# A change to a kernel

A Trainium2 kernel in Tile for eight cores. Each change is traced through the code before it is run; then its result is given, and at the end why.

## The inputs

From the reference program:

~~~python
D_MODEL = 1024
BATCH = 1
SEQ = 256
DEPTH = 2
ATTN_HEADS = 8
ATTN_HEAD_DIM = 128
ATTN_WIDTH = ATTN_HEADS * ATTN_HEAD_DIM
MOBA_BLOCK = 256
MOBA_TOPK = 3
MOBA_QUERY_BLOCK = 32
SSM_HEADS = 16
SSM_HEAD_DIM = 64
SSM_WIDTH = SSM_HEADS * SSM_HEAD_DIM
SSM_GROUPS = 2
SSM_STATE = 128
SSM_CONV = 4
SSM_CHUNK = 128
SSM_CONV_CH = SSM_WIDTH + 2 * SSM_GROUPS * SSM_STATE
SGU_GROUPS = 8
SGU_GROUP_DIM = 128
SGU_WIDTH = SGU_GROUPS * SGU_GROUP_DIM
SGU_CHUNK = 128
N_BRANCHES = 3
FFN_HIDDEN = 2816
NORM_EPS = 1e-6
IN_SIZES = (ATTN_WIDTH, ATTN_WIDTH, ATTN_WIDTH, SSM_WIDTH, SSM_CONV_CH, SSM_HEADS,
            SGU_WIDTH, SGU_WIDTH, N_BRANCHES * D_MODEL)
IN_COLS = sum(IN_SIZES)
kernel_name = "hybrid_moba_ssd_gmlp_macaron_block"
F32 = jnp.float32
~~~

The reference program's inputs, by name, type and shape, before any split over the cores:

~~~text
x: bfloat16 [1, 256, 1024]
ffn1_pre_g: bfloat16 [2, 1024]
ffn1_w_gu: bfloat16 [2, 1024, 5632]
ffn1_w_down: bfloat16 [2, 2816, 1024]
ffn1_post_g: bfloat16 [2, 1024]
mix_pre_g: bfloat16 [2, 1024]
w_in: bfloat16 [2, 1024, 10768]
conv_w: bfloat16 [2, 4, 1536]
conv_b: bfloat16 [2, 1536]
dt_bias: bfloat16 [2, 16]
a_log: bfloat16 [2, 16]
d_skip: bfloat16 [2, 16]
ssm_norm_g: bfloat16 [2, 1024]
sgu_ln_g: bfloat16 [2, 1024]
sgu_ln_b: bfloat16 [2, 1024]
sgu_w: bfloat16 [2, 8, 128, 128]
sgu_b: bfloat16 [2, 8, 128]
p_attn: bfloat16 [2, 1024, 1024]
p_ssm: bfloat16 [2, 1024, 1024]
p_sgu: bfloat16 [2, 1024, 1024]
w_out: bfloat16 [2, 1024, 1024]
mix_post_g: bfloat16 [2, 1024]
ffn2_pre_g: bfloat16 [2, 1024]
ffn2_w_gu: bfloat16 [2, 1024, 5632]
ffn2_w_down: bfloat16 [2, 2816, 1024]
ffn2_post_g: bfloat16 [2, 1024]
~~~

## The kernel

This version passes the check below. Parts that the changes do not touch are left out, as marked.

~~~python
import ml_dtypes
import numpy as np
from concourse import mybir
from concourse import bass
BF = mybir.dt.bfloat16
F32 = mybir.dt.float32
I32 = mybir.dt.int32
AF = mybir.ActivationFunctionType
ALU = mybir.AluOpType
AX = mybir.AxisListType
ENG = mybir.EngineType
DEP = mybir.DependencyInfo(mybir.DependencyClass.Sync, mybir.DependencyReason.DATA)
C8 = ("core_a", "core_b", "hbm")
G8 = [list(range(8))]
L = 2
HID = 352
# ... lines 17 to 22 stand in the diff
RA, RB, RC = 0.3814957815201432, -3.313318205610174, 4.934562195494963
EPS_HI = 0.0010223388671875
EPS_LO = 1024 * 1e-6 - EPS_HI
def input_shard_spec():
    cols = (None, None, C8)
    rows = (None, C8, None)
    return {
        "ffn1_w_down": rows, "ffn2_w_down": rows, "w_out": rows,
        "p_attn": cols, "p_ssm": cols, "p_sgu": cols,
# ... lines 32 to 35 left out
def _const_tables():
    i = np.arange(128)
    ident = np.eye(128)
    upper = (i[:, None] <= i[None, :]).astype(np.float64)
    mask = np.where(i[:, None] <= i[None, :], 0.0, NEG)
    sel = (i[:, None] % 16 == np.arange(16)[None, :]).astype(np.float64)
    table = np.concatenate([upper, -upper, mask, mask, sel[:, :]], axis=1).astype(np.float32)
    ident = ident.astype(ml_dtypes.bfloat16)
    bias = np.zeros((8, 128, 256), np.float32)
    q, k = i[:, None], i[None, :]
    for h in range(8):
        s = 2.0 ** (-(h + 1.0))
# ... lines 48 to 53 stand in the diff
    grp = pid // 4
    table_np, bias_np, ident_np = _const_tables()
# ... lines 56 to 70 stand in the diff
        prm0 = wt.tile([16, 128], BF, name="prm0")
        prm = wt.tile([80, 128], BF, name="prm")
        SY.dma_start(out=xin[0][:], in_=xrow[:, 0, :])
        SY.dma_start(out=prm0[:], in_=ins["ffn1_pre_g"].rearrange("l (k p) -> (l k) p", p=128))
        SY.dma_start(out=ident[:], in_=ident_d[:, :])
# ... lines 76 to 82 stand in the diff
            for n, key in enumerate(gkeys[1:]):
# ... lines 84 to 101 stand in the diff
            src = ins[f"ffn{which}_w_gu"]
            for j in range(2):
                for q in range(2):
                    stream(f"wg{which}{l}", wg[:, 4 * q:4 * q + 4, j * HID:(j + 1) * HID],
                           src[l, 512 * q:512 * q + 512, bass.ds(pid * HID + j * 8 * HID, HID)].rearrange("(k p) n -> p k n", p=128), 1.1)
            dn = ins[f"ffn{which}_w_down"][l]
            V.memset(wd[0:32, 2, :], 0.0)
            stream(f"wd{which}{l}", wd[:, 0:2, :], dn[0:256, :].rearrange("(k p) n -> p k n", p=128), 1.6)
            stream(f"wd{which}{l}", wd[32:128, 2, :], dn[256:352, :], 0.6)
            return wg, wd, which, l
        def load_mix_params(l):
            d = {}
            cw = wt.tile([12, 128], BF, name=f"cw{l}")
            cb = wt.tile([1, 3, 128], BF, name=f"cb{l}")
            for s, off in enumerate([pid * 128, grp * 128 + 1024, grp * 128 + 1280]):
                SY.dma_start(out=cw[4 * s:4 * s + 4, :], in_=ins["conv_w"][l, :, bass.ds(off, 128)])
                SY.dma_start(out=cb[0:1, s, :], in_=ins["conv_b"][l:l + 1, bass.ds(off, 128)])
            d["cw"], d["cb"] = cw, cb
            small = wt.tile([128, 4], BF, name=f"small{l}")
            SY.dma_start(out=small[:, 0:2], in_=bc(ins["dt_bias"][l:l + 1, :], [128, 2]))
            SY.dma_start(out=small[:, 2:4], in_=bc(ins["a_log"][l:l + 1, :], [128, 2]))
            dg = wt.tile([3, 128], BF, name=f"dg{l}")
            SY.dma_start(out=dg[0:1, :].rearrange("o (h p) -> o h p", h=2),
                         in_=bc(ins["d_skip"][l:l + 1, :].rearrange("o (h u) -> o h u", u=1), [1, 2, 64]))
            SY.dma_start(out=dg[1:2, :], in_=ins["sgu_ln_g"][l:l + 1, :])
            SY.dma_start(out=dg[2:3, :], in_=ins["ssm_norm_g"][l:l + 1, :])
            bb = wt.tile([128, 128], BF, name=f"bb{l}")
            SY.dma_start(out=bb[:], in_=bc(ins["sgu_ln_b"][l:l + 1, :], [128, 128]))
# ... lines 130 to 135 left out
        def load_mix(l, d):
# ... lines 137 to 156 left out
            for key in ["p_attn", "p_ssm", "p_sgu"]:
                d[key] = wt.tile([128, 8, 128], BF, name=f"{key}{l}")
# ... lines 159 to 161 left out
        f1 = [None, None]
        f2 = [None, None]
        mx = [None, None]
        f1[0] = load_ffn(0, 1)
        release(1e9)
        load_tables()
        mx[0] = load_mix_params(0)
        bias = wt.tile([128, 256], F32, name="bias")
        SY.dma_start(out=bias[:], in_=bias_d[bass.ds(pid, 1), :, :].rearrange("o p n -> p (o n)"))
        load_mix(0, mx[0])
        release(3.0)
        mx[1] = load_mix_params(1)
        f2[0] = load_ffn(0, 2)
        f1[1] = load_ffn(1, 1)
        load_mix(1, mx[1])
        mask2 = wt.tile([128, 256], BF, name="mask2")
        V.tensor_copy(mask2[:], ctab[:, 256:512])
        sel = wt.tile([128, 16], BF, name="sel")
        V.tensor_copy(sel[:], ctab[:, 512:528])
        u01 = wt.tile([128, 128], BF, name="u01")
        V.tensor_copy(u01[:], upper)
        ones = wt.tile([128, 128], BF, name="ones")
        V.memset(ones[:], 1.0)
        epsr = wt.tile([1, 2, 16], BF, name="epsr")
        V.memset(epsr[:, 0, :], EPS_HI)
        V.memset(epsr[:, 1, :], EPS_LO)
        gT0 = wt.tile([128, 16], F32, name="gT0")
        gT = wt.tile([128, 80], F32, name="gT")
        gp0 = ps([128, 16], BF)
        T.transpose(gp0[:], prm0[:], ident[0:16, 0:16])
        V.tensor_scalar(gT0[:], gp0[:], 32.0 * RA, None, op0=ALU.mult)
        def other_gains():
            gps = ps([128, 80], BF)
            T.transpose(gps[:], prm[:], ident[0:80, 0:80])
            V.tensor_scalar(gT[:], gps[:], 32.0 * RA, None, op0=ALU.mult)
            for n in (1, 5):
# ... lines 198 to 242 stand in the diff
                T.transpose(tp[:, k, :], xn[:, 128 * k:128 * k + 128], ident[:])
            ev = sb.tile([128, 8, 128], BF, name="xT", tag=f"xT{h}", bufs=2)
            V.tensor_tensor(ev[:], tp[:], bc(gcol(0, 0).rearrange("p (k a) -> p k a", a=1), [128, 8, 128]), op=ALU.mult)
            xT[h] = ev
        def own_residual():
            tp = ps([128, 8, 32], BF)
            for k in range(8):
                T.transpose(tp[:, k, :], xown[:, 128 * k:128 * k + 128], ident[0:32, 0:32])
            for h in range(2):
# ... lines 252 to 266 stand in the diff
            for j in range(2):
                T.matmul(ss[:], ones[0:1, :], epsr[:, j, :], start=(j == 0), stop=False)
            for k in range(8):
# ... lines 270 to 276 stand in the diff
            sq = sb.tile([128, 8, 16], BF, name="sq", tag=f"sq{h}")
# ... lines 278 to 286 stand in the diff
            if gpre is None:
                V.tensor_tensor(xs[:], fg[:], hn[:], op=ALU.add)
            else:
                V.tensor_tensor(hn[:], fg[:], hn[:], op=ALU.add)
                sq2 = sb.tile([128, 8, 16], BF, name="sq2", tag=f"sq{h}")
# ... lines 292 to 341 stand in the diff
            T.transpose(cps[:], d["cw"][:], ident[0:12, 0:12])
            V.tensor_copy(cwT[:, 0:12], cps[:])
            cp2 = ps([128, 3], BF)
# ... lines 345 to 348 left out
            d["dcol"], d["gcol"], d["ncol"] = cwT[:, 12:13], cwT[:, 13:14], cwT[:, 14:15]
            diag = wt.tile([128, 3, 4, 128], BF, name=f"diag{l}")
# ... lines 351 to 354 left out
            nega = wt.tile([128, 2], F32, name=f"nega{l}")
            A.activation(nega[:], d["small"][:, 2:4], AF.Exp)
            V.tensor_scalar(nega[:], nega[:], -1.0, None, op0=ALU.mult)
            d["nega"] = nega
            wps = ps([128, 128], BF)
            T.transpose(wps[:], d["sgw"][:], ident[:])
            wsp = wt.tile([128, 128], BF, name=f"wsp{l}")
            V.tensor_tensor(wsp[:], wps[:], u01[:], op=ALU.mult)
            d["wsp"] = wsp
            kps = ps([128, 128])
            T.matmul(kps[:], d["bb"][:], wsp[:], start=True, stop=False)
            T.matmul(kps[:], ones[0:1, :], d["sgb"][:], start=False, stop=True)
            kk = wt.tile([128, 128], F32, name=f"kk{l}")
            V.tensor_scalar(kk[:], kps[:], 0.5, None, op0=ALU.mult)
            d["kk"] = kk
            xbc = wt.tile([128, 3, 259], BF, name=f"xbcs{l}")
            V.memset(xbc[:, :, 0:3], 0.0)
# ... lines 372 to 391 stand in the diff
            V.bn_aggr(st[:, 0:2], st6[:])
            V.scalar_tensor_tensor(st[:, 1:2], st[:, 0:1], st[:, 0:1], st[:, 1:2], op0=ALU.mult, op1=ALU.add)
# ... lines 394 to 400 stand in the diff
                for k in range(8):
# ... lines 402 to 419 stand in the diff
            V.tensor_tensor(z[:], z[:], th[:], op=ALU.subtract)
# ... lines 421 to 469 stand in the diff
            for e in range(2):
                T.matmul(sg[:, e, :], dtab[:, e, :], upper, start=False, stop=False)
            T.matmul(sg[:], ident[:], mask2[:].rearrange("p (h i) -> p h i", h=2), start=False, stop=True)
            E = sb.tile([128, 2, 128], F32, name="E", tag=f"E{h}")
            A.activation(E[:], sg[:], AF.Exp)
            if h == 1:
                ar = ps([128, 2, 128])
                for e in range(2):
                    T.matmul(ar[:, e, :], dtab[:, e, :], upper, start=True, stop=True)
                ea = sb.tile([128, 2, 128], F32, name="ea", tag="ea")
                A.activation(ea[:], ar[:], AF.Exp)
            xt_ = ps([128, 128], BF)
            T.transpose(xt_[:], cvx, ident[:])
            cbp = ps([128, 128])
            T.matmul(cbp[:], cvB, cvC, start=True, stop=True)
            if h == 1:
                cbo = ps([128, 128])
                T.matmul(cbo[:], d["cv0"][:, 1, :], cvC, start=True, stop=True)
# ... lines 488 to 513 stand in the diff
                T.matmul(o, xdt[:, e, :], wts[:, e, :], start=True, stop=(h == 0))
                if h == 1:
                    T.matmul(o, d["xde"][:, e, :], wto[:, e, :], start=False, stop=True)
            if h == 0:
# ... lines 518 to 548 stand in the diff
            ysa = sb.tile([128, 8, 65], F32, name="ysa", tag=f"ysa{h}")
# ... lines 550 to 618 stand in the diff
            for k in range(8):
                T.transpose(tp[:, k, :], xk(h, k), ident[:])
            ot = sb.tile([128, 1024], BF, name="ot", tag=f"part{h}")
# ... lines 622 to 625 stand in the diff
~~~

## The check

Each version is built for the chip and then run in the instruction-level simulator with its race detector on. The run must end, and the outputs must be finite and agree with the reference within bounds. A version can fail by a data race, a semaphore race, a deadlock, NaN or inf, wrong values, a read of memory that it has not written, or a refusal by the build. The simulator fills memory that was never written with NaN and refuses most reads of bytes that still belong to an earlier tile. Tile gives a tile its slot at its first write; tiles of one tag take their slots in the order in which the code first writes them, while other ready work may be reordered; a deadlock over slots is found when the kernel is built. The race detector takes semaphore waits and drains, with what follows from them, as order. Queue order serves between TensorE's matmuls and transposes, except in the row-tile case below; on another engine it does not order a compute instruction's write after an earlier compute instruction's read, whatever the distance. It also counts as data races, when nothing orders them, two engines on one PSUM bank and 32-partition quadrant, reads included; two matmuls from different row tiles of one tiling mode into one bank and quadrant; and two Pool instructions in which different Q7 cores both read or both write the same 16 partitions, the cores being counted from each operand's start partition. A wait on an engine's compute instruction covers its earlier compute instructions. Most reads of SBUF or PSUM bytes last written under another tensor's name are refused, padding included.

## Change 1, to the kernel above

~~~diff
--- before.py
+++ after.py
@@ -17,6 +17,7 @@
 NEG = -1.0e30
 EPS = 1e-6
 QS = 128.0 ** -0.5
+START = {"wg10": 7.0, "wd10": 11.0, "vvd0": 16.0, "xbc0": 20.0, "qk0": 24.0}
 GC1 = 0.7978845608028654
 GC2 = 0.035677408136300125
 MAGIC = 1597423007.0
@@ -48,6 +49,136 @@
         bias[h, :, 0:128] = -s * (128 + q - k)
         bias[h, :, 128:256] = np.where(q >= k, -s * (q - k), NEG)
     return table, bias, ident
+class Ref:
+    def __init__(self, tile, chain, shadow, dtype, region):
+        self.tile, self.chain, self.shadow, self.dtype, self.region = tile, chain, shadow, dtype, region
+    def _next(self, step, shadow, dtype=None, region=None):
+        return Ref(self.tile, self.chain + (step,), shadow, dtype or self.dtype, region or self.region)
+    def __getitem__(self, idx):
+        shadow = self.shadow[idx]
+        region = self.region
+        if region is None and not self.chain:
+            idx = idx if isinstance(idx, tuple) else (idx,)
+            region = []
+            for n, i in zip(self.shadow.shape, idx):
+                lo, hi = (i, i + 1) if isinstance(i, int) else i.indices(n)[:2]
+                region.append((lo, hi))
+            region = tuple(region)
+        return self._next(("__getitem__", (idx,), {}), shadow, region=region)
+    def rearrange(self, *a, **k):
+        return self._next(("rearrange", a, k), self.shadow)
+    def broadcast_to(self, shape):
+        return self._next(("broadcast_to", (shape,), {}), np.broadcast_to(np.zeros(1, np.int8), shape))
+    def bitcast(self, dt):
+        ratio = (4 if self.dtype == F32 else 2) / (2 if dt == BF else 4)
+        shape = list(self.shadow.shape)
+        shape[-1] = int(shape[-1] * ratio)
+        return self._next(("bitcast", (dt,), {}), np.broadcast_to(np.zeros(1, np.int8), shape), dtype=dt)
+    def resolve(self):
+        x = self.tile.resolve()
+        for name, a, k in self.chain:
+            x = getattr(x, name)(*a, **k)
+        return x
+class LazyTile(Ref):
+    def __init__(self, rec, make, shape, dtype, psum, prev):
+        super().__init__(self, (), np.broadcast_to(np.zeros(1, np.int8), shape), dtype, None)
+        self.make, self.psum, self.prev, self.real = make, psum, prev, None
+        self.accesses, self.stream, self.left = [], None, 0
+    def resolve(self):
+        if self.real is None:
+            self.real = self.make()
+        return self.real
+def _overlap(a, b):
+    if a is None or b is None:
+        return True
+    return all(x[0] < y[1] and y[0] < x[1] for x, y in zip(a, b))
+class Op:
+    pass
+class Recorder:
+    SEM = 0.13
+    def __init__(self):
+        self.ops, self.tags, self.floor, self.key = [], {}, 0.0, None
+    def tile(self, pool, shape, dtype, name, tag=None, bufs=1, psum=False):
+        prev = None
+        if not psum:
+            line = self.tags.setdefault((id(pool), tag or name), [])
+            prev = line[-bufs] if len(line) >= bufs else None
+        kw = dict(name=name)
+        if tag:
+            kw.update(tag=tag)
+            if not psum:
+                kw.update(bufs=bufs)
+        t = LazyTile(self, lambda: pool.tile(shape, dtype, **kw), shape, dtype, psum, prev)
+        if not psum:
+            line.append(t)
+        return t
+    def add(self, eng, fn, cost, reads, writes, extra=None):
+        op = Op()
+        op.eng, op.fn, op.cost, op.floor, op.key = eng, fn, cost, self.floor, self.key
+        op.preds, op.succs, op.tiles, op.extra, op.done = {}, [], set(), extra, False
+        self.key = None
+        for refs, is_write in ((reads, False), (writes, True)):
+            for r in refs:
+                t = r.tile
+                for o, region, wrote in t.accesses:
+                    if o is not op and (wrote or is_write) and _overlap(region, r.region):
+                        self._pred(op, o)
+                op.tiles.add(t)
+        for refs, is_write in ((reads, False), (writes, True)):
+            for r in refs:
+                r.tile.accesses.append((op, r.region, is_write))
+        self.ops.append(op)
+        return op
+    def _pred(self, op, o):
+        op.preds[o] = 0.0 if o.eng == op.eng == "PE" else self.SEM
+    def engine(self, eng, name):
+        return EngineProxy(self, eng, name)
+class EngineProxy:
+    def __init__(self, rec, eng, name):
+        self.rec, self.eng, self.name = rec, eng, name
+    def __getattr__(self, method):
+        def call(*a, **k):
+            names = ["out"] + [f"_{i}" for i in range(1, len(a))] if "out" not in k else [f"_{i}" for i in range(len(a))]
+            args = dict(zip(names, a))
+            args.update(k)
+            writes = [args[n] for n in ("out", "accum_out") if isinstance(args.get(n), Ref)]
+            reads = [v for n, v in args.items() if isinstance(v, Ref) and n not in ("out", "accum_out")]
+            if self.name == "PE" and method == "matmul" and not k.get("start", True):
+                pass
+            def issue():
+                f = getattr(self.eng, method)
+                f(*[v.resolve() if isinstance(v, Ref) else v for v in a],
+                  **{n: (v.resolve() if isinstance(v, Ref) else v) for n, v in k.items()})
+            out = args["out"]
+            big = [r for r in reads if not r.tile.psum] or [out]
+            n = out.shadow.size // out.shadow.shape[0]
+            if method == "tensor_reduce":
+                n = reads[0].shadow.size // 128
+            ops = self.rec.ops
+            if self.name == "PE":
+                fp32 = method == "matmul" and reads[0].dtype == F32
+                cost = max(0.025, n * 0.000516 * (4 if fp32 else 1))
+                last = ops[-1] if ops else None
+                if last is not None and last.eng == "PE" and last.out is out.tile and last.cost < 0.45 and self.rec.key is None \
+                        and last.floor == self.rec.floor:
+                    extra = self.rec.add("PE", issue, cost, reads, writes)
+                    ops.pop()
+                    for o, lat in extra.preds.items():
+                        if o is not last:
+                            last.preds[o] = lat
+                    for t in extra.tiles:
+                        t.accesses = [(last if o is extra else o, g, w) for o, g, w in t.accesses]
+                    last.tiles |= extra.tiles
+                    last.fns.append(issue)
+                    last.cost += cost
+                    return
+            elif self.name == "ACT":
+                cost = max(0.09, 0.05 + 0.00083 * n)
+            else:
+                cost = 0.065 + 0.00104 * n
+            op = self.rec.add(self.name, issue, cost, reads, writes)
+            op.fns, op.out = [issue], out.tile
+        return call
 def kernel(tc, ins, outs):
     nc = tc.nc
     pid = nc.sync.partition_id()
@@ -56,15 +187,27 @@
     table_d = nc.inline_tensor(table_np, name="const_table")
     ident_d = nc.inline_tensor(ident_np, name="ident")
     bias_d = nc.inline_tensor(bias_np, name="attn_bias")
-    V, A, T, SY = nc.vector, nc.scalar, nc.tensor, nc.sync
+    rec = Recorder()
+    V, A, T = rec.engine(nc.vector, "DVE"), rec.engine(nc.scalar, "ACT"), rec.engine(nc.tensor, "PE")
+    class SY:
+        @staticmethod
+        def dma_start(out, in_):
+            return nc.sync.dma_start(out=out.resolve() if isinstance(out, Ref) else out,
+                                     in_=in_.resolve() if isinstance(in_, Ref) else in_)
+    class Pool:
+        def __init__(self, pool):
+            self.pool = pool
+        def tile(self, shape, dtype, name, tag=None, bufs=1):
+            return rec.tile(self.pool, shape, dtype, name, tag, bufs)
     def bc(ap, shape):
         return ap.broadcast_to(shape)
-    with tc.sbuf_pool(name="wt", bufs=1) as wt, tc.sbuf_pool(name="act", bufs=1) as sb, \
+    with tc.sbuf_pool(name="wt", bufs=1) as wt_pool, tc.sbuf_pool(name="act", bufs=1) as sb_pool, \
             tc.psum_pool(name="psum", bufs=8) as pp:
-        A.preload_act_table_set("exp_and_others")
+        nc.scalar.preload_act_table_set("exp_and_others")
+        wt, sb = Pool(wt_pool), Pool(sb_pool)
         def ps(shape, dtype=F32, name="ps"):
-            return pp.tile(shape, dtype, name=name, tag="ps")
-        xin = [sb.tile([128, 1024], BF, name="xin", tag=f"yaa{h}") for h in range(2)]
+            return rec.tile(pp, shape, dtype, name, "ps", psum=True)
+        xin = [sb.tile([128, 1024], BF, name="xin", tag=f"rx{h}") for h in range(2)]
         xrow = ins["x"].rearrange("b (t p) d -> p (b t) d", p=128)
         ident = wt.tile([128, 128], BF, name="ident")
         gkeys = ["ffn1_pre_g", "ffn1_post_g", "mix_pre_g", "mix_post_g", "ffn2_pre_g", "ffn2_post_g"]
@@ -76,7 +219,7 @@
         SY.dma_start(out=xin[1][:], in_=xrow[:, 1, :])
         ctab = wt.tile([128, 528], F32, name="ctab")
         upper, nupper = ctab[:, 0:128], ctab[:, 128:256]
-        xown = sb.tile([32, 1024], BF, name="xown", tag="yca0")
+        xown = sb.tile([32, 1024], BF, name="xown", tag="xTown")
         def load_tables():
             for h in range(2):
                 SY.dma_start(out=xown[16 * h:16 * h + 16, :], in_=ins["x"][0, bass.ds(pid * 16 + 128 * h, 16), :])
@@ -84,18 +227,26 @@
                 SY.dma_start(out=prm[16 * n:16 * n + 16, :], in_=ins[key].rearrange("l (k p) -> (l k) p", p=128))
             SY.dma_start(out=ctab[:], in_=table_d[:, :])
         queue = []
+        order = []
         def stream(key, out, in_, us):
             queue.append((key, out, in_, us))
+            order.append((key, us))
         def release(us, after=None):
             while queue and us > 0:
-                _, out, in_, t = queue.pop(0)
+                _, out, in_, t = queue[0]
+                old = out.tile.prev
+                if old is not None and not all(o.done for o, _, _ in old.accesses):
+                    break
+                queue.pop(0)
                 i = SY.dma_start(out=out, in_=in_)
                 if after is not None:
                     tc.add_manual_dep(i.ins, after.ins.name, DEP, reason="weights behind the exchange")
                 us -= t
-        def need(key):
+        def flush(key):
             while any(q[0] == key for q in queue):
                 release(0.01)
+        def need(key):
+            rec.key = key
         def load_ffn(l, which):
             wg = wt.tile([128, 8, 2 * HID], BF, name=f"wg{which}_{l}", tag="wg", bufs=3)
             wd = wt.tile([128, 3, 1024], BF, name=f"wd{which}_{l}", tag="wd", bufs=3)
@@ -198,45 +349,53 @@
                 V.tensor_scalar(gT[:, 16 * n - 16:16 * n], gT[:, 16 * n - 16:16 * n], 0.5, None, op0=ALU.mult)
         def gcol(n, l):
             return gT0[:, 8 * l:8 * l + 8] if n == 0 else gT[:, 16 * n + 8 * l - 16:16 * n + 8 * l - 8]
-        def rsqrt_ra(x, n, name):
-            y = sb.tile([128, n], F32, name=name + "_y", tag=f"rs{n}", bufs=2)
+        def rsqrt_ra(h, x, n, name):
+            y = sb.tile([128, n], F32, name=name + "_y", tag=f"rs{n}_{h}", bufs=2)
             V.tensor_scalar(y[:].bitcast(I32), x.bitcast(I32), -0.5, MAGIC, op0=ALU.mult, op1=ALU.add)
-            t = sb.tile([128, n], F32, name=name + "_t", tag=f"rt{n}", bufs=2)
+            t = sb.tile([128, n], F32, name=name + "_t", tag=f"rt{n}_{h}")
             V.tensor_tensor(t[:], y[:], y[:], op=ALU.mult)
             V.tensor_tensor(t[:], t[:], x, op=ALU.mult)
             V.scalar_tensor_tensor(t[:], t[:], RB, t[:], op0=ALU.add, op1=ALU.mult)
             V.scalar_tensor_tensor(y[:], t[:], RC, y[:], op0=ALU.add, op1=ALU.mult)
             return y
-        def tanh(src, n, scale, name):
-            t = sb.tile([128, n], F32, name=name, tag=f"tanh{n}", bufs=2)
+        def tanh(h, src, n, scale, name):
+            t = sb.tile([128, n], F32, name=name, tag=f"tanh{n}_{h}", bufs=1)
             A.activation(t[:], src, AF.Tanh, scale=scale)
             return t
-        def silu2(src, n, out, name):
-            t = tanh(src, n, 0.5, name)
-            V.scalar_tensor_tensor(out, t[:], 1.0, src, op0=ALU.add, op1=ALU.mult)
-        def gelu2(src, out, name):
-            v = sb.tile([128, 128], F32, name=name + "_v", tag="gelu_v", bufs=2)
+        def silu2(h, src, n, out, name):
+            t = tanh(h, src, n, 0.5, name)
+            V.scalar_tensor_tensor(t[:] if out is None else out, t[:], 1.0, src, op0=ALU.add, op1=ALU.mult)
+            return t
+        def gelu2(h, src, out, name):
+            v = sb.tile([128, 128], F32, name=name + "_v", tag=f"gelu_v{h}")
             A.activation(v[:], src, AF.Square)
             V.scalar_tensor_tensor(v[:], v[:], GC1 / GC2, src, op0=ALU.add, op1=ALU.mult)
-            t = tanh(v[:], 128, GC2, name)
-            V.scalar_tensor_tensor(out, t[:], 1.0, src, op0=ALU.add, op1=ALU.mult)
+            A.activation(v[:], v[:], AF.Tanh, scale=GC2)
+            V.scalar_tensor_tensor(out, v[:], 1.0, src, op0=ALU.add, op1=ALU.mult)
         def k8(ap):
             return ap.rearrange("p (k t) -> p k t", k=8)
+        def send(h, dst, src, budget, **pattern):
+            def issue():
+                d = dst.resolve()
+                with tc.collective(replica_groups=G8, shared_outs=[d[:]], sems=1, stream=f"s{h}") as cc:
+                    (r,) = cc.sems
+                    inc = cc.remote_dma_broadcast_einops(d[:], src.resolve(), remote_sem=r, **pattern)
+                    cc.wait_inc(r, inc, acquire=[d[:]])
+                release(budget, cc.last_trigger)
+            us = 0.73 if dst.shadow.size >= 128 * 512 else 0.02
+            op = rec.add("CC", issue, us, [src], [dst[:]], extra=(h, budget))
+            op.fns = [issue]
         def allgather(dst, src, h):
-            with tc.collective(replica_groups=G8, shared_outs=[dst[:]], sems=1, stream=f"s{h}") as cc:
-                (r,) = cc.sems
-                inc = cc.remote_dma_broadcast_einops(dst[:], src, remote_sem=r, repeat="R p f -> S p R f")
-                cc.wait_inc(r, inc, acquire=[dst[:]])
-            release(1.2, cc.last_trigger)
+            send(h, dst, src, 1.2, repeat="R p f -> S p R f")
         xT = [None, None]
         hres = [None, None]
         for h in range(2):
             junk = sb.tile([128, 1024], BF, name="junk", tag=f"part{h}")
-            ss = sb.tile([128, 1], F32, name="ss0", tag="ss0")
+            ss = sb.tile([128, 1], F32, name="ss0", tag=f"ss0{h}")
             A.activation(junk[:], xin[h][:], AF.Square, accum_out=ss[:])
             V.tensor_scalar(ss[:], ss[:], 1024 * EPS, None, op0=ALU.add)
-            r = rsqrt_ra(ss[:], 1, "r0")
-            xn = sb.tile([128, 1024], BF, name="xn0", tag=f"rx{h}")
+            r = rsqrt_ra(h, ss[:], 1, "r0")
+            xn = sb.tile([128, 1024], BF, name="xn0", tag=f"ysa{1 - h}")
             V.tensor_scalar(xn[:], xin[h][:], r[:], None, op0=ALU.mult)
             tp = ps([128, 8, 128], BF)
             for k in range(8):
@@ -252,15 +411,84 @@
                 hr = sb.tile([128, 8, 16], F32, name="hres", tag=f"hres{h}")
                 V.tensor_copy(hr[:], tp[:, :, 16 * h:16 * h + 16])
                 hres[h] = hr
+        def schedule():
+            ops = rec.ops
+            for line in rec.tags.values():
+                for t in line:
+                    if t.prev is not None:
+                        for o in {a[0] for a in t.accesses}:
+                            for p in {a[0] for a in t.prev.accesses}:
+                                rec._pred(o, p)
+            for i, o in enumerate(ops):
+                o.index, o.wait, o.ready, o.end = i, len(o.preds), max(o.floor, START.get(o.key, 0.0)), None
+                for p in o.preds:
+                    p.succs.append(o)
+                for t in o.tiles:
+                    if t.psum:
+                        t.left += 1
+            topo, left = [o for o in ops if not o.preds], {o: len(o.preds) for o in ops}
+            for o in topo:
+                for q in o.succs:
+                    left[q] -= 1
+                    if not left[q]:
+                        topo.append(q)
+            assert len(topo) == len(ops)
+            for o in reversed(topo):
+                tail = max((q.path + q.preds[o] for q in o.succs), default=0.0)
+                o.path = tail + o.cost + (1.6 if o.eng == "CC" else 0.0)
+            free = {"PE": 0.0, "ACT": 0.0, "DVE": 0.0, "CC": 0.0, "SP": 0.0}
+            waiting = {e: [o for o in ops if o.eng == e and not o.wait] for e in free}
+            live, banks, fifo = set(), 8, 0.0
+            streams, done = [0.0, 0.0], []
+            while any(waiting.values()):
+                best = None
+                for e, w in waiting.items():
+                    can = [o for o in w if all(not t.psum or t in live for t in o.tiles) or len(live) < banks]
+                    if not can:
+                        continue
+                    t0 = max(free[e], min(o.ready for o in can))
+                    pick = max((o for o in can if o.ready <= t0 + 1e-9), key=lambda o: (o.path, -o.index))
+                    if best is None or t0 < best[0]:
+                        best = (t0, pick)
+                t0, o = best
+                waiting[o.eng].remove(o)
+                end = t0 + o.cost
+                if o.eng == "CC":
+                    h = o.extra[0]
+                    begin = max(t0 + 0.6, streams[h] + 0.7, fifo)
+                    fifo = begin + o.cost
+                    end = streams[h] = fifo + 0.35
+                    free["CC"] = t0 + 0.3
+                else:
+                    free[o.eng] = end
+                o.start, o.end = t0, end
+                done.append(o)
+                for t in o.tiles:
+                    if t.psum:
+                        live.add(t)
+                        t.left -= 1
+                        if t.left == 0:
+                            live.discard(t)
+                for q in o.succs:
+                    q.wait -= 1
+                    q.ready = max(q.ready, end + q.preds[o])
+                    if not q.wait:
+                        waiting[q.eng].append(q)
+            assert len(done) == len(ops)
+            done.sort(key=lambda o: (o.start, o.index))
+            with tc.manual_schedule(engines={ENG.PE, ENG.Activation, ENG.DVE}):
+                for o in done:
+                    if o.key is not None:
+                        flush(o.key)
+                    for f in o.fns:
+                        f()
+                    o.done = True
+            print("PREDICTED", max(o.end for o in ops))
         def xk(h, k):
             return xT[h][:, k, :]
         def a2a(h, partial):
             rx = sb.tile([128, 1024], BF, name="rx", tag=f"rx{h}")
-            with tc.collective(replica_groups=G8, shared_outs=[rx[:]], sems=1, stream=f"s{h}") as cc:
-                (r,) = cc.sems
-                inc = cc.remote_dma_broadcast_einops(rx[:], partial[:], remote_sem=r, rearrange="R (S t) f -> S (R t) f")
-                cc.wait_inc(r, inc, acquire=[rx[:]])
-            release(2.5, cc.last_trigger)
+            send(h, rx, partial[:], 2.5, rearrange="R (S t) f -> S (R t) f")
             return rx
         def sumsq(sq):
             ss = ps([128, 16])
@@ -270,7 +498,6 @@
                 T.matmul(ss[:], ones[:], sq[:, k, :], start=False, stop=(k == 7))
             return ss
         def finish(h, rx, gpost, gpre):
-            yield 2.9, 0.25
             f = ps([128, 8, 16])
             for k in range(8):
                 T.matmul(f[:, k, :], rx[:, 128 * k:128 * k + 128], sel[:], start=True, stop=True)
@@ -278,9 +505,8 @@
             A.activation(sq[:], f[:], AF.Square)
             fg = sb.tile([128, 8, 16], F32, name="fg", tag=f"fg{h}")
             V.tensor_tensor(fg[:], f[:], bc(gpost.rearrange("p (k o) -> p k o", o=1), [128, 8, 16]), op=ALU.mult)
-            yield 0.35, 0.25
             ss = sumsq(sq)
-            r1 = rsqrt_ra(ss[:], 16, "r1")
+            r1 = rsqrt_ra(h, ss[:], 16, "r1")
             V.tensor_tensor(fg[:], fg[:], bc(r1[:].rearrange("p (o t) -> p o t", o=1), [128, 8, 16]), op=ALU.mult)
             hn = hres[h]
             xs = sb.tile([128, 8, 16], BF, name="xs", tag=f"xs{h}")
@@ -292,50 +518,39 @@
                 A.activation(sq2[:], hn[:], AF.Square)
                 hg = sb.tile([128, 8, 16], F32, name="hg", tag=f"fg{h}")
                 V.tensor_tensor(hg[:], hn[:], bc(gpre.rearrange("p (k o) -> p k o", o=1), [128, 8, 16]), op=ALU.mult)
-                yield 2.1, 0.25
                 ss2 = sumsq(sq2)
-                r2 = rsqrt_ra(ss2[:], 16, "r2")
+                r2 = rsqrt_ra(h, ss2[:], 16, "r2")
                 V.tensor_tensor(xs[:], hg[:], bc(r2[:].rearrange("p (o t) -> p o t", o=1), [128, 8, 16]), op=ALU.mult)
             nx = sb.tile([128, 8, 128], BF, name="xT", tag=f"xT{h}", bufs=2)
-            with tc.collective(replica_groups=G8, shared_outs=[nx[:]], sems=1, stream=f"s{h}") as cc:
-                (r,) = cc.sems
-                inc = cc.remote_dma_broadcast_einops(nx[:], xs[:], remote_sem=r, repeat="R p k t -> S p k (R t)")
-                cc.wait_inc(r, inc, acquire=[nx[:]])
-            release(2.5, cc.last_trigger)
+            send(h, nx, xs[:], 2.5, repeat="R p k t -> S p k (R t)")
             xT[h] = nx
         def evac_partial(h, p0, p1):
             part = sb.tile([128, 1024], BF, name="part", tag=f"part{h}")
             V.tensor_scalar(part[:, 0:512], p0[:], 0.5, None, op0=ALU.mult)
             A.activation(part[:, 512:1024], p1[:], AF.Copy, scale=0.5)
             return part
-        def ffn(h, w, gpost, gpre, arrival, after=None):
+        def ffn(h, w, gpost, gpre):
             wg, wd, which, l = w
-            yield arrival, 1.4
             need(f"wg{which}{l}")
             pg = ps([128, 3, 128])
             for b, off in enumerate((0, 128, 224)):
                 for k in range(8):
                     T.matmul(pg[:, b, :], wg[:, k, off:off + 128], xk(h, k), start=(k == 0), stop=(k == 7))
             gf = pg[:].rearrange("p a b -> p (a b)")
-            r = sb.tile([128, 384], F32, name="sg2", tag="sg2", bufs=2)
-            silu2(gf, 384, r[:], "ffs")
-            yield 0.0, 1.4
+            r = silu2(h, gf, 384, None, "ffs")
             pu = ps([128, 3, 128])
             for b, off in enumerate((0, 128, 224)):
                 for k in range(8):
                     T.matmul(pu[:, b, :], wg[:, k, HID + off:HID + off + 128], xk(h, k), start=(k == 0), stop=(k == 7))
             hid = sb.tile([128, 3, 128], BF, name="hid", tag=f"hid{h}")
             V.tensor_tensor(hid[:].rearrange("p a b -> p (a b)"), r[:], pu[:].rearrange("p a b -> p (a b)"), op=ALU.mult)
-            yield 0.8, 1.3
             need(f"wd{which}{l}")
             p0, p1 = ps([128, 512]), ps([128, 512])
             for n, p in enumerate((p0, p1)):
                 for b in range(3):
                     T.matmul(p[:], hid[:, b, :], wd[:, b, 512 * n:512 * n + 512], start=(b == 0), stop=(b == 2))
             rx = a2a(h, evac_partial(h, p0, p1))
-            if after is not None and h == 1:
-                after()
-            yield from finish(h, rx, gpost, gpre)
+            finish(h, rx, gpost, gpre)
         def prep(l, d):
             cwT = wt.tile([128, 15], F32, name=f"cwT{l}")
             cps = ps([128, 12], BF)
@@ -372,20 +587,19 @@
             d["xbcs"] = xbc
             d["KT"] = wt.tile([128, 256], BF, name=f"KT{l}")
             d["Vt"] = wt.tile([128, 2, 128], BF, name=f"Vt{l}")
-        def mixer(l, h, d, gpost, gpre, arrival):
-            yield arrival, 0.9
+        def mixer(l, h, d, gpost, gpre):
             need(f"vvd{l}")
             pv = ps([128, 258])
             for k in range(8):
                 T.matmul(pv[:], xk(h, k), d["vvd"][:, k, :], start=(k == 0), stop=(k == 7))
             vg = sb.tile([128, 128], F32, name="vg", tag=f"vg{h}")
-            gelu2(pv[:, 128:256], vg[:], "gv")
+            gelu2(h, pv[:, 128:256], vg[:], "gv")
             A.activation(d["Vt"][:, h, :], pv[:, 0:128], AF.Copy)
-            s = sb.tile([128, 2], F32, name="dts", tag="dts")
+            s = sb.tile([128, 2], F32, name="dts", tag=f"dts{h}")
             V.tensor_tensor(s[:], pv[:, 256:258], d["small"][:, 0:2], op=ALU.add)
-            st6 = sb.tile([128, 6], F32, name="st6", tag="st6")
+            st6 = sb.tile([128, 6], F32, name="st6", tag=f"st6{h}")
             V.bn_stats(st6[:], vg[:])
-            ab = sb.tile([128, 2], F32, name="dtab", tag="dtab")
+            ab = sb.tile([128, 2], F32, name="dtab", tag=f"dtab{h}")
             V.scalar_tensor_tensor(ab[:], s[:], -1.0, s[:], op0=ALU.mult, op1=ALU.max)
             A.activation(ab[:], ab[:], AF.Exp, scale=-1.0)
             st = sb.tile([128, 3], F32, name="st", tag=f"st{h}")
@@ -394,7 +608,6 @@
             V.tensor_scalar(st[:, 1:2], st[:, 1:2], 8.0, None, op0=ALU.mult)
             sta = sb.tile([128, 8, 2], F32, name="sta", tag=f"sta{h}")
             allgather(sta, st[:, 0:2], h)
-            yield 0.0, 1.4
             need(f"xbc{l}")
             px = ps([128, 3, 128])
             for c in range(3):
@@ -402,18 +615,18 @@
                     T.matmul(px[:, c, :], d["xbc"][:, k, c, :], xk(h, k), start=(k == 0), stop=(k == 7))
             xbc = d["xbcs"]
             A.activation(xbc[:, :, 3 + 128 * h:131 + 128 * h], px[:], AF.Copy)
-            rc2 = sb.tile([128, 2], F32, name="rc2", tag="rc2")
+            rc2 = sb.tile([128, 2], F32, name="rc2", tag=f"rc2{h}")
             V.tensor_scalar(rc2[:], ab[:], 2.0, None, op0=ALU.add)
             V.reciprocal(rc2[:], rc2[:])
-            z = sb.tile([128, 2], F32, name="spz", tag="spz")
+            z = sb.tile([128, 2], F32, name="spz", tag=f"spz{h}")
             V.tensor_tensor(z[:], ab[:], rc2[:], op=ALU.mult)
-            z2 = sb.tile([128, 2], F32, name="spz2", tag="spz2")
+            z2 = sb.tile([128, 2], F32, name="spz2", tag=f"spz2{h}")
             V.tensor_tensor(z2[:], z[:], z[:], op=ALU.mult)
-            y0 = sb.tile([128, 2], F32, name="sp0", tag="sp0")
+            y0 = sb.tile([128, 2], F32, name="sp0", tag=f"sp0{h}")
             V.tensor_scalar(y0[:], z2[:], 0.4, 2.0 / 3.0, op0=ALU.mult, op1=ALU.add)
             V.tensor_tensor(y0[:], y0[:], z2[:], op=ALU.mult)
             V.scalar_tensor_tensor(y0[:], y0[:], 2.0, z[:], op0=ALU.add, op1=ALU.mult)
-            th = sb.tile([128, 2], F32, name="spt", tag="spt")
+            th = sb.tile([128, 2], F32, name="spt", tag=f"spt{h}")
             A.activation(th[:], y0[:], AF.Tanh, scale=0.5)
             V.tensor_scalar(z2[:], z2[:], 2.0, 2.0, op0=ALU.mult, op1=ALU.add)
             V.scalar_tensor_tensor(y0[:], s[:], 0.0, y0[:], op0=ALU.max, op1=ALU.add)
@@ -421,49 +634,44 @@
             V.tensor_tensor(z[:], z[:], z2[:], op=ALU.mult)
             dt = sb.tile([128, 2], F32, name="dt", tag=f"dt{h}")
             V.tensor_tensor(dt[:], y0[:], z[:], op=ALU.add)
-            dta = sb.tile([128, 2], F32, name="dta", tag="dta")
+            dta = sb.tile([128, 2], F32, name="dta", tag=f"dta{h}")
             V.tensor_tensor(dta[:], dt[:], d["nega"][:], op=ALU.mult)
             dtab = sb.tile([128, 2, 128], F32, name="dtabc", tag=f"dtabc{h}")
             V.tensor_copy(dtab[:], bc(dta[:].rearrange("p (h o) -> p h o", o=1), [128, 2, 128]))
-            yield 0.0, 0.9
             need(f"qk{l}")
             pq = ps([128, 2, 128])
             for c in range(2):
                 for k in range(8):
                     T.matmul(pq[:, c, :], d["qk"][:, k, c, :], xk(h, k), start=(k == 0), stop=(k == 7))
-            qT = sb.tile([128, 128], BF, name="qT", tag="qT")
+            qT = sb.tile([128, 128], BF, name="qT", tag=f"qT{h}")
             A.activation(qT[:], pq[:, 0, :], AF.Copy, scale=QS)
             A.activation(d["KT"][:, 128 * h:128 * h + 128], pq[:, 1, :], AF.Copy)
-            yield 0.0, 0.9
             pc = ps([128, 3, 128])
             for c in range(3):
                 T.matmul(pc[:, c, :], d["cb"][0:1, c, :], ones[0:1, :], start=True, stop=False)
                 for t in range(4):
                     T.matmul(pc[:, c, :], d["diag"][:, c, t, :], xbc[:, c, 128 * h + t:128 * h + t + 128], start=False, stop=(t == 3))
             cv = sb.tile([128, 3, 128], BF, name="cv", tag=f"cv{h}")
-            silu2(pc[:].rearrange("p a b -> p (a b)"), 384, cv[:].rearrange("p a b -> p (a b)"), "conv")
+            silu2(h, pc[:].rearrange("p a b -> p (a b)"), 384, cv[:].rearrange("p a b -> p (a b)"), "conv")
             d[f"cv{h}"] = cv
-            yield 0.0, 0.2
             nk = 128 * (h + 1)
             sc = ps([128, nk])
             T.matmul(sc[:], qT[:], d["KT"][:, 0:nk], start=True, stop=True)
-            sbias = sb.tile([128, 256], F32, name="sbias", tag="sbias")
+            sbias = sb.tile([128, 256], F32, name="sbias", tag=f"sbias{h}")
             V.tensor_tensor(sbias[:, 0:nk], sc[:], bias[:, 256 - nk:256], op=ALU.add)
-            nm = sb.tile([128, 1], F32, name="nm", tag="nm")
+            nm = sb.tile([128, 1], F32, name="nm", tag=f"nm{h}")
             V.tensor_reduce(nm[:], sbias[:, 0:nk], axis=AX.X, op=ALU.max, negate=True)
-            pe = sb.tile([128, 256], F32, name="pe", tag="pe")
-            sm = sb.tile([128, 1], F32, name="sm", tag="sm")
+            pe = sbias
+            sm = sb.tile([128, 1], F32, name="sm", tag=f"sm{h}")
             A.activation(pe[:, 0:nk], sbias[:, 0:nk], AF.Exp, bias=nm[:], accum_out=sm[:])
-            yield 0.0, 0.9
             need(f"zu{l}")
             pz = ps([128, 2, 128])
             for c in range(2):
                 for k in range(8):
                     T.matmul(pz[:, c, :], d["zu"][:, k, c, :], xk(h, k), start=(k == 0), stop=(k == 7))
             V.reciprocal(sm[:], sm[:])
-            pn = sb.tile([128, 256], BF, name="pn", tag="pn")
+            pn = sb.tile([128, 256], BF, name="pn", tag=f"pn{h}")
             V.tensor_scalar(pn[:, 0:nk], pe[:, 0:nk], sm[:], None, op0=ALU.mult)
-            yield 0.0, 1.0
             cvx, cvB, cvC = cv[:, 0, :], cv[:, 1, :], cv[:, 2, :]
             sg = ps([128, 2, 128])
             T.matmul(sg[:], nupper, dtab[:], start=True, stop=False)
@@ -488,26 +696,24 @@
             pt = ps([128, 2, 128], BF)
             for j in range(h + 1):
                 T.transpose(pt[:, j, :], pn[:, 128 * j:128 * j + 128], ident[:])
-            ptS = sb.tile([128, 2, 128], BF, name="ptS", tag="ptS")
+            ptS = sb.tile([128, 2, 128], BF, name="ptS", tag=f"ptS{h}")
             A.activation(ptS[:, 0:h + 1, :], pt[:, 0:h + 1, :], AF.Copy)
             xdt = sb.tile([128, 2, 64], BF, name="xdt", tag=f"xdt{h}")
             V.tensor_tensor(xdt[:], xt_[:].rearrange("p (h q) -> p h q", h=2), bc(dt[:].rearrange("p (h o) -> p h o", o=1), [128, 2, 64]), op=ALU.mult)
-            wts = sb.tile([128, 2, 128], BF, name="wts", tag="wts")
+            wts = sb.tile([128, 2, 128], BF, name="wts", tag=f"wts{h}")
             V.tensor_tensor(wts[:], E[:], bc(cbp[:].rearrange("p (o i) -> p o i", o=1), [128, 2, 128]), op=ALU.mult)
             if h == 1:
                 wto = sb.tile([128, 2, 128], BF, name="wto", tag="wto")
                 V.tensor_tensor(wto[:], ea[:], bc(cbo[:].rearrange("p (o i) -> p o i", o=1), [128, 2, 128]), op=ALU.mult)
             zs = sb.tile([128, 128], F32, name="zs", tag=f"zs{h}")
-            silu2(pz[:, 0, :], 128, zs[:], "z")
-            yield 0.0, 0.1
+            silu2(h, pz[:, 0, :], 128, zs[:], "z")
             pya = ps([128, 128])
             for j in range(h + 1):
                 T.matmul(pya[:], d["Vt"][:, j, :], ptS[:, j, :], start=(j == 0), stop=(j == h))
             ya = sb.tile([128, 128], BF, name="ya", tag=f"ya{h}")
             A.activation(ya[:], pya[:], AF.Copy)
-            yaa = sb.tile([128, 8, 128], BF, name="yaa", tag=f"yaa{h}")
+            yaa = sb.tile([128, 8, 128], BF, name="yaa", tag=f"part{h}")
             allgather(yaa, ya[:], h)
-            yield 0.3, 0.2
             py = ps([128, 128])
             for e in range(2):
                 o = py[64 * e:64 * e + 64, :]
@@ -518,31 +724,30 @@
                 xde = wt.tile([128, 2, 64], BF, name=f"xde{l}")
                 V.tensor_tensor(xde[:], xdt[:], bc(E[:, :, 127:128], [128, 2, 64]), op=ALU.mult)
                 d["xde"] = xde
-            yt = sb.tile([128, 128], F32, name="yt", tag="yt")
+            yt = sb.tile([128, 128], F32, name="yt", tag=f"yt{h}")
             V.scalar_tensor_tensor(yt[:], cvx, d["dcol"], py[:], op0=ALU.mult, op1=ALU.add)
-            ysx = sb.tile([128, 128], F32, name="ysx", tag=f"ysx{h}")
+            ysx = yt
             V.tensor_tensor(ysx[:], yt[:], zs[:], op=ALU.mult)
-            ysq = sb.tile([128, 128], BF, name="ysq", tag="ysq")
+            ysq = sb.tile([128, 128], BF, name="ysq", tag=f"ysq{h}")
             A.activation(ysq[:], ysx[:], AF.Square)
             pay = sb.tile([128, 65], F32, name="pay", tag=f"pay{h}")
             V.tensor_scalar(pay[:, 0:64].bitcast(BF), ysx[:], d["ncol"], None, op0=ALU.mult)
-            S = sb.tile([128, 2], F32, name="lnS", tag="lnS")
+            S = sb.tile([128, 2], F32, name="lnS", tag=f"lnS{h}")
             V.tensor_reduce(S[:], sta[:].rearrange("p r s -> p s r"), axis=AX.X, op=ALU.add)
-            X = sb.tile([128, 1], F32, name="lnX", tag="lnX")
+            X = sb.tile([128, 1], F32, name="lnX", tag=f"lnX{h}")
             V.scalar_tensor_tensor(X[:], S[:, 0:1], S[:, 0:1], S[:, 1:2], op0=ALU.mult, op1=ALU.subtract)
             V.tensor_scalar(X[:], X[:], -1.0, 256 * EPS, op0=ALU.mult, op1=ALU.add)
             V.tensor_scalar(S[:, 0:1], S[:, 0:1], 0.125, None, op0=ALU.mult)
-            rl = rsqrt_ra(X[:], 1, "rl")
-            vh = sb.tile([128, 128], BF, name="vh", tag="vh")
+            rl = rsqrt_ra(h, X[:], 1, "rl")
+            vh = sb.tile([128, 128], BF, name="vh", tag=f"vh{h}")
             V.tensor_scalar(vh[:], vg[:], S[:, 0:1], rl[:], op0=ALU.subtract, op1=ALU.mult)
             u = sb.tile([128, 128], F32, name="u", tag=f"u{h}")
-            gelu2(pz[:, 1, :], u[:], "gu")
-            yield 0.0, 1.4
+            gelu2(h, pz[:, 1, :], u[:], "gu")
             need(f"g{l}")
             pgt = ps([128, 384])
             for k in range(8):
                 T.matmul(pgt[:], xk(h, k), d["g"][:, k, :, :].rearrange("p a b -> p (a b)"), start=(k == 0), stop=(k == 7))
-            gs = sb.tile([128, 384], F32, name="gs", tag=f"gs{h}")
+            gs = sb.tile([128, 384], BF, name="gs", tag=f"gs{h}")
             pst = ps([128, 1])
             T.matmul(pst[:], ysq[:], ones[:, 0:1], start=True, stop=True)
             A.activation(pay[:, 64:65], pst[:], AF.Copy)
@@ -550,69 +755,59 @@
             allgather(ysa, pay[:], h)
             psv = ps([128, 128])
             T.matmul(psv[:], vh[:], d["wsp"][:], start=True, stop=True)
-            sv = sb.tile([128, 128], F32, name="sv", tag="sv")
+            sv = sb.tile([128, 128], F32, name="sv", tag=f"sv{h}")
             V.scalar_tensor_tensor(sv[:], psv[:], d["gcol"], d["kk"][:], op0=ALU.mult, op1=ALU.add)
             yc = sb.tile([128, 128], BF, name="yc", tag=f"yc{h}")
             V.tensor_tensor(yc[:], sv[:], u[:], op=ALU.mult)
-            yca = sb.tile([128, 8, 128], BF, name="yca", tag=f"yca{h}")
+            yca = sb.tile([128, 8, 128], BF, name="yca", tag=f"rx{h}")
             allgather(yca, yc[:], h)
             A.activation(gs[:], pgt[:], AF.Tanh, scale=0.5)
             V.tensor_scalar(gs[:], gs[:], 1.0, None, op0=ALU.add)
-            pb = ps([128, 3, 128])
             m = sb.tile([128, 3, 128], BF, name="m", tag=f"m{h}")
-            def project(c, wp, key, y):
+            def project(pb, wp, key, y):
                 need(key)
                 for k in range(8):
-                    T.matmul(pb[:, c, :], y[:, k, :], wp[:, k, :], start=(k == 0), stop=(k == 7))
-            yield 0.6, 0.45
-            project(0, d["p_attn"], f"p_attn{l}", yaa[:])
-            V.tensor_tensor(m[:, 0, :], pb[:, 0, :], gs[:, 0:128], op=ALU.mult)
-            yield 0.5, 0.45
-            project(1, d["p_ssm"], f"p_ssm{l}", ysa[:, :, 0:64].bitcast(BF))
-            X2 = sb.tile([128, 1], F32, name="ssX", tag="ssX")
+                    T.matmul(pb[:], y[:, k, :], wp[:, k, :], start=(k == 0), stop=(k == 7))
+            pb0 = ps([128, 128])
+            project(pb0, d["p_attn"], f"p_attn{l}", yaa[:])
+            V.tensor_tensor(m[:, 0, :], pb0[:], gs[:, 0:128], op=ALU.mult)
+            pb1 = ps([128, 128])
+            project(pb1, d["p_ssm"], f"p_ssm{l}", ysa[:, :, 0:64].bitcast(BF))
+            X2 = sb.tile([128, 1], F32, name="ssX", tag=f"ssX{h}")
             V.tensor_reduce(X2[:], ysa[:, :, 64:65].rearrange("p r s -> p s r"), axis=AX.X, op=ALU.add)
             V.tensor_scalar(X2[:], X2[:], 1024 * 256 * EPS, None, op0=ALU.add)
-            rs = rsqrt_ra(X2[:], 1, "rssm")
-            V.scalar_tensor_tensor(m[:, 1, :], pb[:, 1, :], rs[:], gs[:, 128:256], op0=ALU.mult, op1=ALU.mult)
-            yield 0.5, 0.45
-            project(2, d["p_sgu"], f"p_sgu{l}", yca[:])
-            V.tensor_tensor(m[:, 2, :], pb[:, 2, :], gs[:, 256:384], op=ALU.mult)
-            yield 0.8, 0.2
+            rs = rsqrt_ra(h, X2[:], 1, "rssm")
+            V.scalar_tensor_tensor(m[:, 1, :], pb1[:], rs[:], gs[:, 128:256], op0=ALU.mult, op1=ALU.mult)
+            pb2 = ps([128, 128])
+            project(pb2, d["p_sgu"], f"p_sgu{l}", yca[:])
+            V.tensor_tensor(m[:, 2, :], pb2[:], gs[:, 256:384], op=ALU.mult)
             pm = ps([128, 128])
             for c in range(3):
                 T.matmul(pm[:], m[:, c, :], ident[:], start=(c == 0), stop=(c == 2))
             mg = sb.tile([128, 128], BF, name="mg", tag=f"mg{h}")
             V.tensor_copy(mg[:], pm[:])
-            yield 0.5, 0.45
             need(f"wo{l}")
             p0, p1 = ps([128, 512]), ps([128, 512])
             T.matmul(p0[:], mg[:], d["wo"][:, 0:512], start=True, stop=True)
             T.matmul(p1[:], mg[:], d["wo"][:, 512:1024], start=True, stop=True)
             rx = a2a(h, evac_partial(h, p0, p1))
-            yield from finish(h, rx, gpost, gpre)
-        AG_IN = 3.6
-        def before_mixer():
-            other_gains()
-            own_residual()
-            prep(0, mx[0])
+            finish(h, rx, gpost, gpre)
         def network(h):
             for l in range(L):
-                yield from ffn(h, f1[l], gcol(1, l), gcol(2, l), AG_IN if l else 0.0, None if l else before_mixer)
-                yield from mixer(l, h, mx[l], gcol(3, l), gcol(4, l), AG_IN)
-                if h == 0 and l == 0:
-                    f2[1] = load_ffn(1, 2)
-                yield from ffn(h, f2[l], gcol(5, l), gcol(0, 1) if l == 0 else None, AG_IN, None if l else lambda: prep(1, mx[1]))
-        if True:
-            halves = [network(0), network(1)]
-            pend = [next(g) for g in halves]
-            end, count, pe_free = [0.0, 0.0], [0, 0], 0.0
-            while pend[1] is not None:
-                ready = [end[h] + pend[h][0] if pend[h] else 1e9 for h in range(2)]
-                h = 0 if pend[0] and (count[0] == count[1] or ready[0] <= ready[1]) else 1
-                start = max(ready[h], pe_free)
-                end[h] = pe_free = start + pend[h][1]
-                count[h] += 1
-                pend[h] = next(halves[h], None)
+                ffn(h, f1[l], gcol(1, l), gcol(2, l))
+                mixer(l, h, mx[l], gcol(3, l), gcol(4, l))
+                ffn(h, f2[l], gcol(5, l), gcol(0, 1) if l == 0 else None)
+        rec.floor = 5.0
+        other_gains()
+        own_residual()
+        rec.floor = 14.0
+        prep(0, mx[0])
+        rec.floor = 50.0
+        prep(1, mx[1])
+        rec.floor = 0.0
+        f2[1] = load_ffn(1, 2)
+        for h in range(2):
+            network(h)
         orow = outs[0].rearrange("b (t p) d -> p (b t) d", p=128)
         for h in range(2):
             tp = ps([128, 8, 128], BF)
@@ -622,4 +817,7 @@
             tpf = tp[:].rearrange("p k d -> p (k d)")
             A.activation(ot[:, 0:512], tpf[:, 0:512], AF.Copy)
             V.tensor_copy(ot[:, 512:1024], tpf[:, 512:1024])
-            SY.dma_start(out=orow[:, h, :], in_=ot[:])
+            def store(h=h, ot=ot):
+                SY.dma_start(out=orow[:, h, :], in_=ot[:])
+            rec.add("SP", store, 0.8, [ot[:]], []).fns = [store]
+        schedule()
~~~

### Trace

1. The diff, hunk by hunk.
 - `START`: model times for five weight keys.
 - `Ref`, `LazyTile`, `Recorder`, `EngineProxy`: DVE, ACT and PE calls are recorded with regions and issued later.
 - Kernel head: proxies, pool wrappers; `xin` moves to tag `rx{h}`, `xown` to `xTown`.
 - `release`/`flush`/`need`: a DMA is held until `out.tile.prev` is finished; `need` only sets `rec.key`.
 - Helpers: tags gain `h`; `silu2` and `gelu2` work in place; `send` wraps the collectives; `xn0` moves to `ysa{1-h}`.
 - `schedule()`: list schedule with 8 banks, then emission under `manual_schedule`.
 - `finish`, `ffn`, `mixer`: yields dropped; `pe = sbias`, `ysx = yt`, `yaa` on `part{h}`, `yca` on `rx{h}`, `gs` BF, `pb` split in three.
 - Tail: floors, network recorded per half, store recorded, `schedule()`.

2. Is emission order a valid program order? `_pred` covers write/read, read/write and write/write on overlapping regions. `q.ready = max(q.ready, end + q.preds[o])` puts each start at or after every predecessor's end, and all costs are positive. `done.sort(key=lambda o: (o.start, o.index))` therefore keeps producers first. Tile then tracks the emitted accesses itself.

3. Regions. `tile[:]` yields only the first range, and `zip` in `_overlap` stops there, so it counts as whole. `xT[h][:, k, :]` gives (k, k+1). A second index, such as `y[:, k, :]` on the bitcast `ysa`, keeps the outer region. Bitcast of `pay[:, 0:64]` gives shape 128; of `ysa[:, :, 0:64]`, (128, 8, 128). Conservative throughout.

4. Merging of PE calls: could `start=True` of one group clear another group still open in the same bank? The Trainium skill's PSUM page says such a clear covers the whole bank on the written quadrants. `pg`: each matmul costs 128*0.000516 = 0.066; merging continues while `last.cost < 0.45`, so seven per op. Boundaries fall at 7, 14, 21, 24, groups end at 8, 16, 24: every op straddles a group and overlaps the next. `pq` and `pz`: 7, 14, 16 against 8, 16. `pc`: five per group, boundaries 7, 14, 15 against 5, 10. All chained. `f` is eight at 0.025, one op; each `sumsq` is ten at 0.025, one op. `sg`: 0.528 alone, then the two `e` parts merge at 0.528, then the mask matmul overlapping both. Transposes split 7+1 and may swap, but nothing accumulates. Groups stay whole.

5. Weights: `need` marks only the next added op. `pu` and `p1` carry no key; can they be emitted before the DMA is issued? In `ffn`, except for the `wg10` op that `START` can delay, `pg`'s first op and `pu`'s become ready together when `xT` lands; `pg` has the longer path (tanh and the multiply follow), so it is picked first. For `wd`, `p0` splits into ops of 2 and 1 matmuls, likewise `p1`; the tail is 0.065+0.00104*512 = 0.597 on DVE for `p0`, 0.05+0.00083*512 = 0.475 on ACT for `p1`. `p0` wins, key first. Same for `wo`. `START` could delay the keyed `wg10` op to 7.0 while `pu` goes ahead, or the keyed `wd10` op to 11.0 while `p1` goes ahead, but `f1[0]` was issued whole by `release(1e9)` during recording, so its bytes are ordered by Tile. Other keys sit on single chained tiles. Closed.

6. Can `flush` spin for ever, `release` breaking on an unfinished `old`? FFN tiles have three buffers: loads are f1[0], f2[0], f1[1], f2[1], and only f2[1] has a `prev`, f1[0]. The keyed op on `wg21` has every access of f1[0]'s `wg` as predecessor through `rec.tags`, hence done. `wd21` likewise. The left-out lines of `load_mix` may use tags; the same predecessor rule applies to their keyed ops. `V.memset(wd[0:32, 2, :], 0.0)` is emitted later than the f1[0] DMA, but it writes partitions 0-31 against 32-127, and `wd` block 2's matmul overlaps it, so it precedes the read.

7. Shared tags. `part0`: junk, part, yaa, part, part, and so on, ending in ot; each waits for all accesses of its predecessor, `yaa`'s projection included. `rx0`: xin, rx, yca, rx. `ysa0`: `xn0` of h=1 (2048 B), then ysa (2080 B). `rs1_h` with two buffers: rl and rssm may start in either order, but each waits for the tile two back, so two live at most. `tanh384_h` with one buffer: FFN and conv in record order. Peers write the new buffers remotely; `shared_outs=[d[:]]` and `acquire` remain, and every core emits the same order.

8. Halves: half 0 is recorded first through both layers. Half 1 reads `d["cv0"]`, `KT`, `Vt`, `xbcs`, `xde` of its own layer. Layer 1's half-0 `cv` reuses tag `cv0`; links are made in `schedule()` after half 1 is recorded, so the reuse waits for half 1's layer-0 reads. Half 1 layer 0 needs nothing of layer 1: no cycle.

9. PSUM slots. A PE op held for a bank may get a `start` earlier than the op that freed it, since `t0` uses only `free` and `ready`. Does sorting then deadlock? Each engine's `free` is monotone, so its sorted sequence equals its processing sequence, and that sequence held at most eight live tiles. The freeing op depends only on ops processed earlier; PE waits and proceeds. `best` of `None` would stop the build if all eight jammed; live tiles such as `pb0` wait on `gs`, which needs `pgt`, and the whole greedy run cannot be done by hand. Longer-path readers drain banks quickly; no jam is visible.

10. Bank sharing: ACT reads `pq[:, 0, :]` while PE fills `pq[:, 1, :]`. The recorder permits the overlap, yet Tile serialises same-bank accesses of two engines within a tensor, in emission order. No race follows.

11. In-place forms: `pe` over `sbias`, `v` through Tanh, `t` in `silu2`: same elements in and out. `gs` in bf16 holds values in 0 to 2, and `m` is bf16 already; a small rounding. Every new operand is SBUF or PSUM on DVE or ACT, legal.

12. Space: dropped `yaa`, `yca` (8192 B), `sg2` (3072), `pe` (1024), `ysx` (1024), half of `gs` (1536); added `xTown` 2048 and per-half copies of about 4 KiB plus small tiles. No growth.

13. Forecast: no certain fault appears. The riskiest access is the unkeyed read of `wd` by `p1`, closed by `pick = max(..., key=lambda o: (o.path, -o.index))` with `p0`'s longer tail. The remaining doubt is a bank jam, or slots under `manual_schedule`. A pass is expected.

Verdict before the run: it passes the check (chance of passing: 73 in 100).

### Result

The version passed the check.

## Why change 1 passed

A near version deadlocked:

~~~text
concourse.bass_interp.DeadlockException: Deadlock detected!
Tile wd2_1_289 (needed by I-290, InstMemset from kernel.py::153) is waiting for a slot of tag 'wd' of pool 'wt' (bufs=3); all of that tag's slots are held by wd1_0_119, wd1_1_234, wd2_0_216.
If the tiles on a line above must be live at the same time, raise bufs= for their tag or give some of them another tag.
Core 0, ins I-313, InstTensorTensor from kernel.py::153 deadlocked waiting for instruction I-290, InstMemset from kernel.py::153 to start in instruction I-313
Core 0, ins I-324, InstTensorScalarPtr from kernel.py::153 deadlocked waiting for instruction I-313, InstTensorTensor from kernel.py::153 to start in instruction I-324
[cut]
~~~

From that version to this one:

~~~diff
--- before.py
+++ after.py
@@ -121,7 +121,4 @@
             for r in refs:
                 t = r.tile
-                if not t.accesses and t.prev is not None:
-                    for o, _, _ in t.prev.accesses:
-                        self._pred(op, o)
                 for o, region, wrote in t.accesses:
                     if o is not op and (wrote or is_write) and _overlap(region, r.region):
@@ -417,4 +414,10 @@
         def schedule():
             ops = rec.ops
+            for line in rec.tags.values():
+                for t in line:
+                    if t.prev is not None:
+                        for o in {a[0] for a in t.accesses}:
+                            for p in {a[0] for a in t.prev.accesses}:
+                                rec._pred(o, p)
             for i, o in enumerate(ops):
                 o.index, o.wait, o.ready, o.end = i, len(o.preds), max(o.floor, START.get(o.key, 0.0)), None
@@ -424,5 +427,12 @@
                     if t.psum:
                         t.left += 1
-            for o in reversed(ops):
+            topo, left = [o for o in ops if not o.preds], {o: len(o.preds) for o in ops}
+            for o in topo:
+                for q in o.succs:
+                    left[q] -= 1
+                    if not left[q]:
+                        topo.append(q)
+            assert len(topo) == len(ops)
+            for o in reversed(topo):
                 tail = max((q.path + q.preds[o] for q in o.succs), default=0.0)
                 o.path = tail + o.cost + (1.6 if o.eng == "CC" else 0.0)
~~~

The easiest place to break was the first write of `wd2_1`. The call `f2[1] = load_ffn(1, 2)` records `V.memset(wd[0:32, 2, :], 0.0)` before either `network(h)` is recorded. That tile's `prev` is f1[0]'s `wd`, three tiles back under a tag of three slots.

The near version linked a tile to `t.prev.accesses` inside `add`, at the tile's first access. At that moment `wd1_0` had only its own memset in the list; none of its matmuls, from either half, was there yet. So the new memset was free to be placed early on DVE, and `tc.manual_schedule` keeps that place. It then waited for a slot held by `wd1_0_119`, while I-313 waited for I-290 to start, and I-324 for I-313. That `wd1_0`'s remaining readers depend on DVE work behind I-290 is likely; the printed part of the message does not show the whole cycle.

This version links in `schedule()`, after everything is recorded: `for p in {a[0] for a in t.prev.accesses}: rec._pred(o, p)`. The memset now follows every use of `wd1_0`. Such links point to ops recorded later, so `path` needs the `topo` order; its assert excludes a cycle.

The deciding rule, that a tile takes its slot at first write, is stated in the check; the message shows the full tag blocking that write.

On a chip. No chip run of this version is shown, and a pass in the simulator leaves that open.

The trace in hindsight. The forecast was right. Steps 6 and 8 decided it: step 6 uses the `rec.tags` links for the keyed ops on f2[1]'s tiles, and step 8 states that links are made after half 1 is recorded. Step 6 traced the memset against f1[0]'s DMA and the matmul that reads `wd` block 2, not f2[1]'s memset taking a slot, and step 13 named `p1`'s read as riskiest instead. Recounted costs, merge boundaries and bytes agree with the code. One phrase in step 4 is too wide: not every op of `pg` straddles a group, since the first (matmuls 1 to 7) and the last (22 to 24) lie inside one; the ops are chained because each boundary between them falls inside a group, so step 4's conclusion stands. Step 9 left the bank jam open without a full run of the greedy loop, and step 6 rested partly on left-out lines of `load_mix`; the pass settles both.

To carry over. When a recorder reorders instructions and the next tile of a tag is written in the record before the old tile's readers are recorded, check that slot-reuse links are built after all accesses are known, and that the priority pass does not assume record order.
